# A change to a kernel

A Trainium2 kernel in raw Bass. Each change is traced through the code before it is run; then its result is given, and at the end why.

## The inputs

From the reference program:

~~~python
D_MODEL = 1024
BATCH = 1
SEQ = 256
DEPTH = 1
N_META = 16
GDN_HEADS = 8
GDN_DK = 128
GDN_DV = 128
CONV_WIDTH = 4
CHUNK = 64
ATT_HEADS = 8
ATT_KV_HEADS = 2
ATT_HD = 128
ATT_GROUP = ATT_HEADS // ATT_KV_HEADS
IDX_HEADS = 8
IDX_HD = 64
TOPK_MAX = 256
Q_BLOCK = 128
ROPE_THETA = 10000.0
D_FF = 4 * D_MODEL
EPS = 1e-6
GDN_QK_W = GDN_HEADS * GDN_DK
GDN_V_W = GDN_HEADS * GDN_DV
ATT_Q_W = ATT_HEADS * ATT_HD
ATT_KV_W = ATT_KV_HEADS * ATT_HD
SPLITS = (GDN_QK_W, GDN_QK_W, GDN_V_W, GDN_V_W, GDN_HEADS, GDN_HEADS,
          ATT_Q_W, ATT_KV_W, ATT_KV_W, IDX_HEADS * IDX_HD, IDX_HD, IDX_HEADS,
          D_MODEL, D_MODEL)
N_IN = sum(SPLITS)
DEPTH_2 = 2
N_A_LAYERS = DEPTH_2 // 2
N_B_LAYERS = DEPTH_2 - N_A_LAYERS
RET_HEADS = 4
RET_QK_DIM = D_MODEL // RET_HEADS
RET_V_DIM = 2 * RET_QK_DIM
RET_CHUNK = 128
DIFF_HEAD_DIM = 64
DIFF_HEADS = D_MODEL // (2 * DIFF_HEAD_DIM)
D_FF_2 = ((8 * D_MODEL // 3 + 127) // 128) * 128
CONV_WIDTH_2 = 3
ROPE_BASE = 10000.0
def setup_inputs(seed=0):
    out = dict(first_inputs(seed))
    for name, value in second_inputs(seed + 1).items():
        if name != "x":
            out[name + "_2"] = value
    return out
def setup_inputs(seed=0):
    import zlib
    import numpy as np
    out = dict(_drawn_inputs(seed))
    spreads = {}
    factors = {'post_mlp_norm': 2.693,
     'a_norm_post_2': 4.49,
     'kv_norm_2': 5.011,
     'b_norm_pre_2': 7.735,
     'b_norm_post_2': 63.671,
     'b_subln_2': 58.531,
     'ffn_norm_pre_2': 2.99,
     'ffn_norm_post_2': 4.402,
     'ffn_conv_b_2': 3.004}
    for name, (base, spread) in spreads.items():
        noise = np.random.default_rng([zlib.crc32(name.encode()), seed]).standard_normal(out[name].shape)
        drawn = base * np.exp(spread * noise) if base else spread * noise
        out[name] = __import__('jax').numpy.asarray(drawn.astype(out[name].dtype))
    for name, factor in factors.items():
        out[name] = (out[name] * factor).astype(out[name].dtype)
    return out
~~~

## The kernel

This version passes the check below. Parts that the changes do not touch are left out, as marked.

~~~python
import math
from contextlib import ExitStack
import numpy as np
import concourse.bass as bass
from concourse import mybir
F32 = mybir.dt.float32
F32R = mybir.dt.float32r
ALU = mybir.AluOpType
ACT = mybir.ActivationFunctionType
AX = mybir.AxisListType
P = 128
D = 1024
KT = D // P
NCOL = 256
META = 16
SEQ = 256
# ... lines 17 to 24 left out
FT2 = FF2 // P
# ... lines 26 to 28 left out
STREAM = [("small", 1), ("qkv", 12), ("iq", 2), ("av", 1), ("ak", 1), ("aq", 4), ("gb", 4), ("z", 4),
# ... lines 30 to 32 left out
FIRST = {}
_at = 0
for _name, _count in STREAM:
    FIRST[_name] = _at
# ... lines 37 to 84 left out
        self.eng, self.sem, self.n = eng, sem, 0
    def link(self, ins):
        ins.then_inc(self.sem, 1)
        self.n = self.n + 1
        self.eng.wait_ge(self.sem, self.n)
def slots(eng, name, step, body=4, chain=None, links=0, lead=0):
    first, count = FIRST[name], dict(STREAM)[name]
# ... lines 92 to 95 left out
        before = chain.n if chain else 0
# ... lines 97 to 105 left out
def program(nc, stream, params, const1, const2, x_in, x_tok, gains, y_out):
    ctx = ExitStack()
    with ctx:
        base = -(-nc.sbuf_base // 64) * 64
        arena = ctx.enter_context(nc.sbuf_tensor("arena", [P, (nc.sbuf_usable_end - base) // 4 - 32], F32))
        del arena
        def at(name, off, shape, dt=F32):
            return nc.alloc_sbuf_tensor_at(name, shape, dt, offset=base + off)
        RAW_N = 4
        raw = at("raw", 0, [P, RAW_N, KT, NCOL])
        wlo = at("wlo", 0, [P, RAW_N, KT, NCOL], F32R)
        whi = at("whi", 32768, [P, RAW_N, KT, NCOL], F32R)
# ... lines 118 to 125 left out
        eps = nxt("eps", [P, 3])
# ... lines 127 to 142 left out
        ss = nxt("ss", [P, 4])
        bs = nxt("bs", [P, 2])
        rc = nxt("rc", [P, 2])
# ... lines 146 to 155 left out
        HB = PC + 4 * NC1
        h = at("h", HB, [P, KT, T1])
        ht = at("ht", HB, [P, 2, D])
        B = HB + 8704
        xhi = at("xhi", B, [P, KT, T1], F32R)
        xlo = at("xlo", B + 8704, [P, KT, T1], F32R)
# ... lines 162 to 181 left out
        junk = at("junk", B + 92672, [P, D])
# ... lines 183 to 224 left out
        uhi = at("uhi", B + 17408, [P, 32, SEQ], F32R)
        ulo = at("ulo", B + 50176, [P, 32, SEQ], F32R)
# ... lines 227 to 231 left out
        ro = at("ro", B + 72704, [P, 4, 2, 512])
        rss = at("rss", B + 109568, [P, 2, 8])
        rjunk = at("rjunk", B + 110080, [P, 2, 512])
        rt1 = at("rt1", B + 99328, [P, 2, SEQ])
        rt2 = at("rt2", B + 101376, [P, 2, SEQ])
# ... lines 237 to 242 stand in the diff
        fy = at("fy", B + 70656, [P, 2, 2, SEQ])
        fs = at("fs", B + 66560, [P, 2, SEQ])
# ... lines 245 to 249 left out
        dv = at("dv", B + 50176, [P, 2, 1024])
# ... lines 251 to 262 left out
        PS = [ctx.enter_context(nc.psum_tensor(f"lin{n}", [P, 2, 512], F32)) for n in range(2)]
        AUX = [ctx.enter_context(nc.psum_tensor(f"aux{n}", [P, 512], F32)) for n in range(4)]
        def sem(name):
            return ctx.enter_context(nc.semaphore(name))
        w_loaded = [sem(f"w_loaded{r}") for r in range(RAW_N)]
        hi_ready = sem("hi_ready")
        lo_ready = sem("lo_ready")
        slot_done = sem("slot_done")
        pair_free = [sem(f"pair_free{n}") for n in range(2)]
# ... lines 272 to 285 left out
        def S(name):
            if name not in named:
                named[name] = sem(name)
            return named[name]
        filled = [0] * 4
        USE = {}
# ... lines 292 to 295 left out
        def fill(name):
            bank, n = USE[name]
# ... lines 298 to 300 left out
        def is_full(ins, name):
            ins.then_inc(aux_full[USE[name][0]], 1)
        def full(eng, name):
            bank, n = USE[name]
            eng.wait_ge(aux_full[bank], n)
            return AUX[bank]
        def is_free(ins, name):
            ins.then_inc(aux_free[USE[name][0]], 1)
        def pcol(name, n=0, count=1):
            return par[:, PCOL[name] + n:PCOL[name] + n + count]
        def pdyn(name, n, count=1):
# ... lines 312 to 316 left out
        ident = cst("ident")
# ... lines 318 to 356 left out
        for bank, name in ((0, "vt0_0"), (1, "kt0_0"), (2, "vt1_0"), (3, "kt1_0"), (0, "vt1_1"), (1, "kt1_1"),
                           (2, "gb0_0"), (3, "gb1_0"), (0, "gb1_1"), (1, "kk0_0"), (2, "kk1_0"), (3, "qk1_0"),
                           (0, "kk1_1"), (1, "qk1_1")):
# ... lines 360 to 371 left out
        for bank, name in ((2, "r1_0"), (0, "gb2_0"), (1, "gb2_1"), (3, "r1_1")):
# ... lines 373 to 375 left out
        for bank, name in ((2, "kk2_0"), (3, "qk2_0"), (0, "v1_0"), (1, "v1_1"), (2, "kk2_1"), (3, "qk2_1"),
                           (0, "vt2_0"), (1, "vt2_1"), (2, "o1_0"), (3, "s1_0"), (2, "o1_1"), (1, "s1_1")):
# ... lines 378 to 388 left out
        for bank, name in ((0, "v2_0"), (1, "v2_1"), (2, "o2_0"), (3, "o2_1")):
# ... lines 390 to 398 left out
        for hh in range(4):
            use(hh, f"rs{hh}")
        for hh in range(4):
# ... lines 402 to 413 left out
        for bank, name in ((1, "dw0"), (2, "dw1"), (3, "dp2"), (0, "dt6"), (1, "dt7"), (2, "dp3"), (3, "dw2"), (0, "dw3")):
            use(bank, name)
        use_turn("ffn1")
        def load_hi(s0, it):
            if s0 >= NSLOT:
                return
            nc.scalar.wait_ge(w_loaded[s0 % 4], 16 * (s0 // 4 + 1) + 16 * it)
            if s0 >= RAW_N:
                nc.scalar.wait_ge(slot_done, s0 - RAW_N + 1 + 4 * it)
            nc.scalar.copy(whi[:, s0 % 4], raw[:, s0 % 4]).then_inc(hi_ready, 1)
        def load_lo(s0, it):
            if s0 >= NSLOT:
                return
# ... lines 427 to 432 stand in the diff
            if u0 >= 2:
                nc.tensor.wait_ge(pair_free[u0 % 2], u0 // 2 + it * per)
        def mm3(out, s0, kt, cols, hi, lo, start, stop, swap=False):
            wh, wl = whi[:, s0 % 4, kt, cols], wlo[:, s0 % 4, kt, cols]
            if swap:
                trio = ((hi, wh), (hi, wl), (lo, wh))
            else:
                trio = ((wh, hi), (wh, lo), (wl, hi))
            for n, (a, b) in enumerate(trio):
                ins = nc.tensor.matmul(out, a, b, start=start and n == 0, stop=stop and n == 2)
            return ins
        def feature_slot(s0, pair, hi, lo, ready=None):
            T = hi.shape[-1]
            step = 2 if ready else KT
            for k1 in range(0, KT, step):
                if ready:
                    nc.tensor.wait_ge(S(ready), k1 // 2 + 1)
                for t in range(2):
                    for kt in range(k1, k1 + step):
# ... lines 452 to 470 stand in the diff
                ins = mm3(out, s0, kt, cols, hi[:, kt, t0:t0 + m], lo[:, kt, t0:t0 + m], kt == 0, kt == KT - 1,
                          swap=True)
            return ins
        POST = {"wout": "postmix", "down": "postmlp", "ro": "postret", "do": "postdiff", "fd0": "postffn0",
                "fd1": "postffn1"}
# ... lines 476 to 481 stand in the diff
        n = 0
        for name, count in STREAM:
# ... lines 484 to 496 stand in the diff
        def quarters(w, s0):
            return w[:, s0 % 4].rearrange("p (k a) n -> p k (a n)", a=2)
        def part_of(name, j):
# ... lines 500 to 514 stand in the diff
                        pair_in(u, 0, 0)
                    if name == "ro":
                        for t in range(2):
                            after(pe, f"rw{g}_{t}")
# ... lines 519 to 571 stand in the diff
            for c in range(2):
                ins = nc.tensor.transpose(b[:, c * P:c * P + P], rcol[:, c:c + 1].to_broadcast([P, P]), ident)
            is_full(ins, "rstd_" + name)
# ... lines 575 to 585 left out
        def after(eng, name):
            bank, n = USE[name]
            eng.wait_ge(aux_free[bank], n)
        def pair_done(eng, u):
            eng.wait_ge(pair_free[u % 2], u // 2 + 1)
# ... lines 591 to 594 left out
        def _(sp):
# ... lines 596 to 599 left out
            sp.dma_start(raw[:, 0], stream[0]).then_inc(w_loaded[0], 16)
            sp.dma_start(raw[:, 1], stream[1]).then_inc(w_loaded[1], 16)
# ... lines 602 to 604 left out
            for s in range(2, 4):
                sp.dma_start(raw[:, s], stream[s]).then_inc(w_loaded[s], 16)
            sp.dma_start(c1[:, head:NC1], const1[:, head:NC1]).then_inc(c1_in, 16)
            with sp.Fori(1, NSLOT // 4) as it:
                for r in range(4):
                    sp.wait_ge(slot_done, it * 4 + (r - 3))
                    slot = stream[bass.ds(it * 4 + r, 1)].rearrange("o p k n -> (o p) k n")
                    sp.dma_start(raw[:, r], slot).then_inc(w_loaded[r], 16)
            for s in range(NSLOT // 4 * 4, NSLOT):
                sp.wait_ge(slot_done, s - 3)
                sp.dma_start(raw[:, s % 4], stream[s]).then_inc(w_loaded[s % 4], 16)
            sp.wait_ge(S("h_postffn1"), 4)
            sp.dma_start(y_out[:, 0], ht[:, 0]).then_inc(out_done, 16)
            for n in range(2):
                a = slice(n * 512, n * 512 + 512)
                sp.wait_ge(S("h_postffn1"), 7 + 2 * n)
                sp.dma_start(y_out[:, 1, a], ht[:, 1, a]).then_inc(out_done, 16)
            sp.wait_ge(out_done, 48)
        def pool_low(pool, first, end):
            for s in range(first, end):
                pool.wait_ge(lo_ready, s - 1)
                pool.wait_ge(hi_ready, s)
                nc.gpsimd.tensor_tensor(wlo[:, s % 4], raw[:, s % 4], whi[:, s % 4].bitcast(F32), ALU.subtract)\
                    .then_inc(lo_ready, 1)
# ... lines 629 to 631 left out
        def pool_body(pool, own):
# ... lines 633 to 640 left out
            pool.dma_start(ht[:], x_tok).then_inc(S("ht_in"), 16)
# ... lines 642 to 647 left out
            for k in range(2):
                def tail(s0, it, j):
# ... lines 650 to 657 left out
                    nc.gpsimd.tensor_tensor(flo[:, bass.ds(j + 4 * it, 1)], fu[:, s0 % 2].unsqueeze(1),
                                            fhi[:, bass.ds(j + 4 * it, 1)].bitcast(F32), ALU.subtract).then_inc(S("f_lo"), 1)
                slots(pool, f"fu{k}", tail)
                pool.wait_ge(S(["h_postret", "h_postdiff"][k]), 9)
                pool_gain(pool, f"fd{k}")
# ... lines 663 to 684 stand in the diff
                                                   scale=pcol("b_pre", kt))
                    ins.then_inc(S("x2hi"), 1)
# ... lines 687 to 692 stand in the diff
                a = slice(2 * c, 2 * c + 2)
                nc.scalar.copy(xhi[:, a], xf[:, a]).then_inc(S("xhi_mix"), 1)
        def act_layer_out(act, own, name, pre=None):
            tag, group, count = POST[name], GROUP[name], dict(STREAM)[name]
# ... lines 697 to 727 stand in the diff
            act.wait_ge(set_up, 1)
            nc.scalar.activation(gtmp[:, 2, 0, 1:2], eps[:, 0:1], ACT.Sqrt)
            for c in range(4):
# ... lines 731 to 733 left out
                nc.scalar.activation(sq[:, a], h[:, a], ACT.Square).then_inc(S("sq_mix"), 1)
# ... lines 735 to 739 left out
            act.wait_ge(slot_done, 1)
            nc.scalar.copy(ik[:], PS[0][:, 0, 0:T1])
            nc.scalar.copy(smf[0:24], PS[0][0:24, 1, 0:T1]).then_inc(pair_free[0], 1)
            load_hi(3, 0)
            act.wait_ge(par_in, 16)
            def conv(s0, it, j):
                u0 = pair_first["qkv"] + j
                if j % 4 == 0:
                    nc.scalar.activation(gtmp[:, 2, 0, 1:2], eps[:, 0:1], ACT.Silu)
                act.wait_ge(slot_done, s0 + 1 + 4 * it)
                for t in range(2):
                    col = (2 * j + t) * 4 + 3 + it * 32
                    ins = nc.scalar.activation(ctmp[:, u0 % 2, t], PS[u0 % 2][:, t, 0:T1], ACT.Copy,
                                               scale=pdyn("conv", col))
                ins.then_inc(S("conv_tap"), 1)
                load_hi(s0 + 3, it)
                act.wait_ge(pair_free[u0 % 2], u0 // 2 + 1 + 2 * it)
# ... lines 757 to 761 left out
            for name in ("wbg",):
                for j in range(4):
                    act.wait_ge(S("merged"), j + 1)
                    nc.scalar.copy(xhi[:, 2 * j:2 * j + 2, 0:SEQ], merged[:, 2 * j:2 * j + 2]).then_inc(S("mhi"), 1)
                    load_hi(FIRST[name] + j + 3, 0)
            act_layer_out(act, own, "wout", "mlp")
            def up(s0, it, j):
                u0 = pair_first["up"] + j
# ... lines 770 to 1131 left out
        def act_ffn(act, own, k):
# ... lines 1133 to 1135 left out
            def conv(s0, it, j):
                u0 = pair_first[f"fu{k}"] + j
# ... lines 1138 to 1144 left out
                for t in range(2):
                    ins = nc.scalar.activation(ft[:, p, t], fy[:, p, t], ACT.Identity,
                                               scale=pdyn(f"f_conv{k}", (t * FT2 + j) * 3 + 2 + 12 * it),
                                               bias=pdyn(f"f_bias{k}", t * FT2 + j + 4 * it))
# ... lines 1149 to 1155 left out
            last = FT2 - 1
            high((FIRST[f"fu{k}"] + last) % 2, slice(last, FT2), k * FT2 + last, 0)
            act_layer_out(act, own, f"fd{k}", "diff" if k == 0 else None)
        def dve_mix(dve, own):
            dve.wait_ge(gain_in, 16)
            for kt in range(KT):
                if kt % 4 == 0:
                    dve.wait_ge(x_loaded[kt // 4], 16)
                nc.vector.tensor_scalar(xg[:, kt], h[:, kt], pcol("pre_mix", kt), None, ALU.mult).then_inc(S("xg"), 1)
            after(dve, "norm_mix")
            own.link(nc.vector.reciprocal(rstd[:], rstd[:]))
            def low(c):
                dve.wait_ge(S("xhi_mix"), c + 1)
                a = slice(2 * c, 2 * c + 2)
                nc.vector.tensor_tensor(xlo[:, a], xf[:, a], xhi[:, a].bitcast(F32), ALU.subtract)\
                    .then_inc(S("xlo_mix"), 1)
# ... lines 1172 to 1183 left out
        def dve_layer_out(dve, own, name, pre=None):
            tag, group, count = POST[name], GROUP[name], dict(STREAM)[name]
            def gained(u, c, lo, hi, base):
                return nc.vector.tensor_tensor(yt[:, c, base + lo:base + hi], PS[u % 2][:, c, lo:hi],
                                               gp[:, base + lo:base + hi], ALU.mult)
# ... lines 1189 to 1250 stand in the diff
                    for q in range(2):
                        kt = 2 * b + q
                        ins = nc.vector.scalar_tensor_tensor(x2lo[:, kt], k[:, q * SEQ:q * SEQ + SEQ],
                                                             pcol("b_pre", kt), x2hi[:, kt].bitcast(F32), ALU.mult,
                                                             ALU.subtract)
# ... lines 1256 to 1262 stand in the diff
                load_lo(s0 + 3, it)
            slots(nc.vector, name, step)
        def dve_body(dve, own):
# ... lines 1266 to 1272 left out
            def conv(s0, it, j):
                u0 = pair_first["qkv"] + j
# ... lines 1275 to 1284 left out
                ins.then_inc(pair_free[u0 % 2], 1)
# ... lines 1286 to 1556 left out
            def residual(s, g):
                b = full(dve, f"r{s}_{g}")
                after(dve, f"vt{s}_{g}")
                for q in range(4):
                    hh = 4 * g + q
                    p_ = PROBLEMS[s][hh]
                    ins = nc.vector.scalar_tensor_tensor(vbs[s][:, hh], b[:, q * P:q * P + P], kgrow[:, p_:p_ + 1],
                                                         vbs[s][:, hh], ALU.mult, ALU.add)
                is_free(ins, f"r{s}_{g}")
# ... lines 1566 to 1733 left out
            def low(hh):
                for t in range(2):
                    dve.wait_ge(S("rhi"), 2 * hh + t + 1)
                    b = full(dve, f"rw{hh}_{t}")
                    a = slice(4 * hh, 4 * hh + 4)
                    is_free(nc.vector.tensor_tensor(rlo[:, a, t * P:t * P + P], wide(b[:], P),
                                                    rhi[:, a, t * P:t * P + P].bitcast(F32), ALU.subtract), f"rw{hh}_{t}")
# ... lines 1741 to 1893 left out
        def pe_body(pe):
# ... lines 1895 to 2066 left out
            gate_part(11, 0, 4)
            pe_first_level(pe, 1)
# ... lines 2069 to 2079 stand in the diff
                return mkv[:, base // 8 - 1]
            t0 = META + (s - 1) * P
            return qkv[:, base + q, t0:t0 + P]
# ... lines 2083 to 2261 left out
        def pe_head_sums(pe, name, parts, T, heads):
            b = fill(name)
            n = 0
            for src, sem_name, count in parts:
                pe.wait_ge(S(sem_name), count)
# ... lines 2267 to 2272 left out
        def pe_token_slot(name, s0, it, j, hi, lo):
            u0 = pair_first[name] + j
# ... lines 2275 to 2278 left out
            ins.then_inc(slot_done, 1)
        def pe_tokens(pe, name, hi, lo):
            slots(pe, name, lambda s0, it, j: pe_token_slot(name, s0, it, j, hi, lo))
        def pe_second(pe):
            x_hi, x_lo = xhi[:, :, 0:SEQ], xlo[:, :, 0:SEQ]
# ... lines 2284 to 2295 left out
            def product(hh):
# ... lines 2297 to 2299 left out
                banks = [fill(f"ro{hh}_{t}") for t in range(2)]
                ins = nc.tensor.matmul(banks[0][:], rp[:, hh, 0:P], rv[:, hh, 0], start=True, stop=True)
                is_full(ins, f"ro{hh}_0")
# ... lines 2303 to 2309 stand in the diff
                    for e in range(4):
# ... lines 2311 to 2344 stand in the diff
                            ins = mm3(PS[u % 2][:, c, 0:SEQ], s, kt, slice(c * P, c * P + P), xh[:, kt], xl[:, kt], kt == 0,
                                      kt == KT - 1)
                if 1 in halves:
                    ins.then_inc(slot_done, 1)
# ... lines 2349 to 2381 left out
            def heads_turned(n):
# ... lines 2383 to 2385 left out
                    after(pe, f"dp{n}")
                b = fill(f"dw{n}")
# ... lines 2388 to 2394 stand in the diff
                    slot_in(s, 0)
                    if g == 0:
                        pair_in(u, 0, 0)
                    for n in (2 * g, 2 * g + 1):
                        after(pe, f"dw{n}")
                wh, wl = quarters(whi, s), quarters(wlo, s)
                for kt in range(4 * g, 4 * g + 4):
                    xh, xl = (a[:, kt, c * P:c * P + P] for a in (dhi, dlo))
# ... lines 2403 to 2408 stand in the diff
                    ins.then_inc(S("tile_postdiff"), 1)
            project("dv", 0)
# ... lines 2411 to 2442 left out
            weighted(3)
            out_part(1, 0)
# ... lines 2445 to 2458 stand in the diff
            nc.gpsimd.memset(ones[:], 1.0)
            nc.gpsimd.memset(eps[:, 0:1], EPS)
# ... lines 2461 to 2483 left out
def halves_of(w):
    w = np.concatenate([w, np.zeros((-w.shape[0] % 512, D), w.dtype)])
    return w.reshape(-1, 4, P, 2, 512).transpose(3, 0, 2, 1, 4).reshape(-1, P, KT, NCOL)
# ... lines 2487 to 2494 left out
def constants():
# ... lines 2496 to 2499 left out
    c = {"ident": np.eye(P), "window": np.tile(np.arange(32) == 15, (P, 1)), "upper": up, "upper16": up & same16, "ones16": same16,
         "spread": (i[:, None] == i[None, :] % 16), "head": i[:, None] // 16 == np.arange(8)[None, :]}
# ... lines 2502 to 2509 left out
    for tag, dim in (("a", 128), ("i", 64)):
# ... lines 2511 to 2513 left out
        turn = np.zeros((P, P), f)
# ... lines 2515 to 2530 left out
def laid_out(v):
    w = v["w_in"][0]
    at = np.cumsum([0, 1024, 1024, 1024, 1024, 8, 8, 1024, 256, 256, 512, 64, 8, 1024, 1024])
# ... lines 2534 to 2537 left out
    parts = {"small": small, "qkv": w[:, 0:3072], "iq": iq, "av": av, "ak": ak, "aq": aq, "z": gz, "ga": gate_a,
# ... lines 2539 to 2543 left out
    for name, count in STREAM:
        if name[:2] == "fu":
            s = pairs_of(v["ffn_w_up_2"][int(name[2])])
        elif name == "dx":
# ... lines 2548 to 2555 stand in the diff
        made.append(s)
    cols = {"pre_mix": tiles_of(v["pre_mix_norm"][0]),
# ... lines 2558 to 2587 left out
~~~

## The check

Each version is built for the chip and then run in the instruction-level simulator with its race detector on. The run must end, and the outputs must be finite and agree with the reference within bounds. A version can fail by a data race, a semaphore race, a deadlock, NaN or inf, wrong values, a read of memory that it has not written, or a refusal by the build. The simulator fills memory that was never written with NaN and refuses most reads of bytes that still belong to an earlier tile.

## Change 1, to the kernel above

~~~diff
--- before.py
+++ after.py
@@ -237,6 +237,7 @@
         rcs = at("rcs", B + 103424, [P, 2, SEQ])
         rhi = at("rhi", B + 33792, [P, 16, SEQ], F32R)
         rlo = at("rlo", B + 17408, [P, 16, SEQ], F32R)
+        fx = at("fx", B + 115712, [P, 2, SEQ])
         fhi = at("fhi", B + 17408, [P, FT2, SEQ], F32R)
         flo = at("flo", B + 39936, [P, FT2, SEQ], F32R)
         ft = at("ft", B + 62464, [P, 2, 2, SEQ])
@@ -427,6 +428,11 @@
             nc.vector.wait_ge(hi_ready, s0 + 4 * it)
             nc.vector.tensor_tensor(wlo[:, s0 % 4], raw[:, s0 % 4], whi[:, s0 % 4].bitcast(F32),
                                     ALU.subtract).then_inc(lo_ready, 1)
+        def load_lo_half(s0, half):
+            nc.vector.wait_ge(hi_ready, s0)
+            a = slice(4 * half, 4 * half + 4)
+            ins = nc.vector.tensor_tensor(wlo[:, s0 % 4, a], raw[:, s0 % 4, a], whi[:, s0 % 4, a].bitcast(F32), ALU.subtract)
+            ins.then_inc(lo_ready if half else S("lo_head"), 1)
         def slot_in(s0, it):
             nc.tensor.wait_ge(lo_ready, s0 + 4 * it)
         def pair_in(u0, it, per):
@@ -452,19 +458,23 @@
                         ins = mm3(PS[pair][:, t, 0:T], s0, kt, slice(t * P, t * P + P), hi[:, kt], lo[:, kt], kt == 0,
                                   kt == KT - 1)
             return ins
-        def turned_slot(s0, pair, hi, lo, pre):
+        def tile_slot(s0, pair, hi, lo, pre, c, places):
+            a = slice(c * P, c * P + P)
+            out = PS[pair][:, c, SEQ:2 * SEQ] if LAYER_OF[pre] != "dx" else PS[pair][:, c, 0:SEQ]
             for kt in range(KT):
-                nc.tensor.wait_ge(S("xhi_" + pre), kt + 1)
-                for t in range(2):
-                    for n, w in enumerate((whi, wlo)):
-                        nc.tensor.matmul(PS[pair][:, t, 0:SEQ], w[:, s0 % 4, kt, t * P:t * P + P], hi[:, kt],
-                                         start=kt == 0 and n == 0, stop=False)
-                nc.tensor.wait_ge(S("xlo_" + pre), kt + 1)
-                for t in range(2):
-                    ins = nc.tensor.matmul(PS[pair][:, t, 0:SEQ], whi[:, s0 % 4, kt, t * P:t * P + P], lo[:, kt],
-                                           start=False, stop=kt == KT - 1)
-                if kt:
-                    turn_second(pre, kt + 3)
+                nc.tensor.wait_ge(S("xhi"), so_far(pre, 2 * KT, c * KT + kt + 1))
+                for n, w in enumerate((whi, wlo)):
+                    nc.tensor.matmul(out, hi[:, kt, a], w[:, s0 % 4, kt], start=kt == 0 and n == 0, stop=False)
+                nc.tensor.wait_ge(S("xlo"), so_far(pre, 2 * KT, c * KT + kt + 1))
+                ins = nc.tensor.matmul(out, lo[:, kt, a], whi[:, s0 % 4, kt], start=False, stop=kt == KT - 1)
+                for n in places.get(kt, ()):
+                    turn(pre, n, 1)
+            return ins
+        def product_turned(pair, pre):
+            nc.tensor.wait_ge(S("fx"), 2 * TILED.index(pre) + 2)
+            for t in range(2):
+                for c in range(2):
+                    ins = nc.tensor.transpose(PS[pair][:, t, c * P:c * P + P], fx[:, c, t * P:t * P + P], ident)
             return ins
         def token_slot(s0, out, hi, lo, cols, m, t0):
             for kt in range(KT):
@@ -476,6 +486,11 @@
         PRE_GAIN = {"mlp": "pre_mlp", "ret": "a_pre", "ffn0": "f_pre0", "diff": "kv", "ffn1": "f_pre1"}
         TAG_OF = {"mlp": "postmix", "ret": "postmlp", "ffn0": "postret", "diff": "postffn0", "ffn1": "postdiff"}
         H_SECOND = (5, 6, 7, 7, 8, 8, 9, 9)
+        EARLY_TURNS, LATE_TURNS = {5: (0, 1), 6: (2, 3)}, {1: (4, 5), 3: (6, 7)}
+        BOUNDARY = tuple(PRE_GAIN)
+        TILED = [pre for pre in BOUNDARY if pre != "diff"]
+        def so_far(pre, per, n):
+            return BOUNDARY.index(pre) * per + n
         LAYER_OF = {"mlp": "up", "ret": "rq", "ffn0": "fu0", "diff": "dx", "ffn1": "fu1"}
         GROUP = {"wout": 2, "down": 8, "ro": 4, "do": 2, "fd0": 6, "fd1": 6}
         pair_first = {}
@@ -484,13 +499,32 @@
             pair_first[name] = n
             n += count // GROUP.get(name, 1)
         def pe_layer(name, hi, lo, body=4, lead=0, ready=None, pre=None):
+            def tiled(s0, u0):
+                for c in range(2):
+                    tile_slot(s0, u0 % 2, hi, lo, pre, c, (EARLY_TURNS, LATE_TURNS)[c]).then_inc(S("product"), 1)
+            def behind_tiled(s0, u0):
+                nc.tensor.wait_ge(S("lo_head"), so_far(pre, 1, 1))
+                for k0, k1 in ((0, 2), (2, 4), (4, KT)):
+                    if k0 == 4:
+                        slot_in(s0, 0)
+                    for t in range(2):
+                        for kt in range(k0, k1):
+                            ins = mm3(PS[u0 % 2][:, t, 0:SEQ], s0, kt, slice(t * P, t * P + P), hi[:, kt], lo[:, kt],
+                                      kt == 0, kt == KT - 1)
+                    if k0 == 0:
+                        product_turned((u0 - 1) % 2, pre).then_inc(slot_done, 1)
+                        pe_spread(pre)
+                return ins
             def step(s0, it, j):
                 u0 = pair_first[name] + j
+                if pre and j == 1:
+                    pair_in(u0, it, body // 2)
+                    behind_tiled(s0, u0).then_inc(slot_done, 1)
+                    return
                 slot_in(s0, it)
                 pair_in(u0, it, body // 2)
                 if pre and j == 0:
-                    turned_slot(s0, u0 % 2, hi, lo, pre).then_inc(slot_done, 1)
-                    pe_spread(pre)
+                    tiled(s0, u0)
                 else:
                     feature_slot(s0, u0 % 2, hi, lo, ready=ready if j == 0 else None).then_inc(slot_done, 1)
             slots(nc.tensor, name, step, body, lead=lead)
@@ -500,15 +534,17 @@
             if name == "do":
                 return j % 2, j // 2
             return j // GROUP[name], j % GROUP[name]
-        def pe_post_layer(pe, name, hi, lo, ready, kts, count, behind=None):
+        def kt_group(name, half, g):
+            return (5, 0, 1, 2, 3, 4)[g] if name[:2] == "fd" and half else g
+        def pe_post_layer(pe, name, hi, lo, ready, kts, count, behind=None, pre=None):
             tag, group, last = POST[name], GROUP[name], dict(STREAM)[name] - 1
             order = [(j, c) for j in range(last + 1) for c in range(2)]
-            if name[:2] == "fd":
-                order[-4:] = (last - 1, 0), (last, 0), (last - 1, 1), (last, 1)
+            order[-4:] = (last - 1, 0), (last, 0), (last - 1, 1), (last, 1)
             for j, c in order:
                 s, g, half = FIRST[name] + j, j % group, j // group
                 u = pair_first[name] + half
-                end = min(4 * g + 4, kts)
+                first = 4 * kt_group(name, half, g)
+                end = min(first + 4, kts)
                 if c == 0:
                     slot_in(s, 0)
                     if g == 0:
@@ -519,53 +555,47 @@
                     else:
                         pe.wait_ge(S(ready), count(end))
                 wh, wl = quarters(whi, s), quarters(wlo, s)
-                for kt in range(4 * g, end):
+                for kt in range(first, end):
                     xh, xl = (a[:, kt, c * P:c * P + P] for a in (hi, lo))
                     for n, (a, b) in enumerate(((xh, wh), (xh, wl), (xl, wh))):
-                        ins = nc.tensor.matmul(PS[u % 2][:, c], a, b[:, kt - 4 * g], start=kt == 0 and n == 0,
-                                               stop=kt == kts - 1 and n == 2)
+                        ins = nc.tensor.matmul(PS[u % 2][:, c], a, b[:, kt - first],
+                                               start=g == 0 and kt == first and n == 0,
+                                               stop=g == group - 1 and kt == end - 1 and n == 2)
+                    if pre and (j, c, kt) == (last, 1, first):
+                        turn_first(pre)
                 if c:
                     ins.then_inc(slot_done, 1)
                 elif g == group - 1:
                     ins.then_inc(S("tile_" + tag), 1)
                 if behind and j == 0 and c:
                     behind()
-        def turn_place(pre, kt):
-            if pre == "diff":
-                return kt // 2, kt % 2 * SEQ
-            return kt % 4, kt // 4 * SEQ
+        def turn_place(kt):
+            return kt // 2, kt % 2 * SEQ
         def turn(pre, kt, c):
-            bank, at = turn_place(pre, kt)
-            return nc.tensor.transpose(AUX[bank][:, at + c * P:at + c * P + P], ht[:, c, kt * P:kt * P + P], ident)
-        def turn_second(pre, kt):
-            if kt >= KT:
+            bank, at = turn_place(kt)
+            if c:
+                nc.tensor.wait_ge(S("xlo"), so_far(pre, 2 * KT, kt // 2 * 2 + 2))
+            nc.tensor.wait_ge(S("h_" + TAG_OF[pre]), H_SECOND[kt] if c else kt // 2 + 1)
+            ins = nc.tensor.transpose(AUX[bank][:, at + c * P:at + c * P + P], ht[:, c, kt * P:kt * P + P], ident)
+            if kt % 2 == 0:
                 return
-            if pre != "diff" and kt >= 4:
-                nc.tensor.wait_ge(S("xlo_" + pre), kt - 3)
-            nc.tensor.wait_ge(S("h_" + TAG_OF[pre]), H_SECOND[kt])
-            ins = turn(pre, kt, 1)
-            if kt < 4 if pre != "diff" else kt % 2 == 0:
-                ins.then_inc(S("turn_" + pre), 1)
+            if c:
+                is_full(ins, f"turn_{pre}{bank}")
             else:
-                is_full(ins, f"turn_{pre}{turn_place(pre, kt)[0]}")
-        def pe_turn(pe, tag, pre):
+                ins.then_inc(S("turn0"), 1)
+        def turn_first(pre):
             for b in range(4):
                 fill(f"turn_{pre}{b}")
             for kt in range(KT):
-                if kt % 2 == 0:
-                    pe.wait_ge(S("h_" + tag), kt // 2 + 1)
                 turn(pre, kt, 0)
-            for kt in range(KT if pre == "diff" else 4):
-                turn_second(pre, kt)
-        def after_turn(eng, pre, kt):
-            bank = turn_place(pre, kt)[0]
-            if pre != "diff" and kt < 4:
-                eng.wait_ge(S("turn_" + pre), kt + 1)
+        def after_turn(eng, pre, kt, c):
+            if c:
+                full(eng, f"turn_{pre}{kt // 2}")
             else:
-                full(eng, f"turn_{pre}{bank}")
-        def turned_tile(pre, kt):
-            bank, at = turn_place(pre, kt)
-            return AUX[bank][:, at:at + SEQ]
+                eng.wait_ge(S("turn0"), so_far(pre, KT // 2, kt // 2 + 1))
+        def turned_tile(kt, c):
+            bank, at = turn_place(kt)
+            return AUX[bank][:, at + c * P:at + c * P + P]
         def pe_spread(name):
             nc.tensor.wait_ge(S("r_" + name), 1)
             b = fill("rstd_" + name)
@@ -663,22 +693,28 @@
                 if k == 0:
                     pool.wait_ge(S("dn_root"), 1)
                     pool_gain(pool, "do")
+        def act_tile(act, pre, c, kts):
+            for kt in kts:
+                after_turn(act, pre, kt, c)
+                nc.scalar.activation(xhi[:, kt, c * P:c * P + P], turned_tile(kt, c), ACT.Copy,
+                                     scale=pcol(PRE_GAIN[pre], kt)).then_inc(S("xhi"), 1)
         def act_pre(act, own, pre):
             def squares(c):
                 return nc.scalar.activation(yt[:, c], ht[:, c], ACT.Square, accum_out=s2[:, c:c + 1])
-            act.wait_ge(S("h_" + TAG_OF[pre]), 4)
             squares(0)
-            for kt in range(KT):
-                after_turn(act, pre, kt)
-                nc.scalar.activation(xhi[:, kt, 0:SEQ], turned_tile(pre, kt), ACT.Copy, scale=pcol(PRE_GAIN[pre], kt))\
-                    .then_inc(S("xhi_" + pre), 1)
+            act_tile(act, pre, 1, range(0, 4))
+            if pre != "diff":
+                act.wait_ge(S("product"), 2 * TILED.index(pre) + 1)
+                u = pair_first[LAYER_OF[pre]]
+                nc.scalar.copy(fx[:, 0], PS[u % 2][:, 0, SEQ:2 * SEQ]).then_inc(S("fx"), 1)
+            act_tile(act, pre, 1, range(4, KT))
             own.link(squares(1))
             nc.scalar.activation(rcol[:], s2[:], ACT.Sqrt, scale=1.0 / D, bias=eps[:, 0:1]).then_inc(S("root_" + pre), 1)
             load_hi(FIRST[LAYER_OF[pre]] + 2, 0)
             if pre == "diff":
                 for b in range(4):
                     k = AUX[USE[f"turn_{pre}{b}"][0]]
-                    act.wait_ge(S("xlo_" + pre), 2 * b + 2)
+                    act.wait_ge(S("xlo"), so_far(pre, 2 * KT, KT + 2 * b + 2))
                     for q in range(2):
                         kt = 2 * b + q
                         ins = nc.scalar.activation(x2hi[:, kt], k[:, q * SEQ:q * SEQ + SEQ], ACT.Copy,
@@ -687,6 +723,13 @@
                 return
             k = full(act, "rstd_" + pre)
             is_free(nc.scalar.copy(rstd[:, 0:SEQ], k[:, 0:SEQ]), "rstd_" + pre)
+        def finished(name, j):
+            half, g = part_of(name, j)
+            if name == "do":
+                return ((0, 0), (1, 0), (0, 1), (1, 1)) if j == 3 else ()
+            return ((half, 0), (half, 1)) if g == GROUP[name] - 1 else ()
+        def squares_count(name, half, c):
+            return (2 * c + half if name == "do" else 2 * half + c) + 1
         def act_high_mix(act):
             for c in range(4):
                 act.wait_ge(S("xf_mix"), c + 1)
@@ -697,31 +740,29 @@
             if name != "do":
                 nc.scalar.activation(gtmp[:, 2, 0, 1:2], eps[:, 0:1], ACT.Sqrt)
             for j in range(count):
-                s = FIRST[name] + j
-                half, g = part_of(name, j)
-                u = pair_first[name] + half
-                if g == group - 1:
-                    for c in range(2):
-                        if c:
-                            act.wait_ge(slot_done, s + 1)
-                        else:
-                            act.wait_ge(S("tile_" + tag), half + 1)
-                        n = 2 * half + c
-                        nc.scalar.activation(junk[:, c * 512:c * 512 + 512], PS[u % 2][:, c], ACT.Square, accum_out=ss[:, n:n + 1])\
-                            .then_inc(S("ss_" + tag), 1)
-                        if half:
-                            act.wait_ge(S("ss_" + tag), n + 1)
-                            nc.scalar.activation(rc[:, c:c + 1], ss[:, n:n + 1], ACT.Sqrt, scale=1.0 / D,
-                                                 bias=bs[:, c:c + 1]).then_inc(S("root_" + tag), 1)
-                        if c == 0 and name == "do" and half == 0:
-                            load_hi(s + 3, 0)
-                        if c == 0 and name == "fd0" and half:
-                            load_hi(s + 2, 0)
-                    if half == 0:
-                        act.wait_ge(S("ss_" + tag), 2)
-                        own.link(nc.scalar.activation(bs[:], ss[:, 0:2], ACT.Identity, scale=1.0 / D, bias=eps[:, 0:1]))
-                if j < count - 1 and not (name == "do" and j % 2 == 0) and not (name == "fd0" and j == count - 2):
-                    load_hi(s + 3, 0)
+                for half, c in finished(name, j):
+                    if half and c and pre:
+                        act_tile(act, pre, 0, range(KT))
+                    u = pair_first[name] + half
+                    if c:
+                        s = FIRST[name] + (j - 1 + half if name == "do" else j)
+                        act.wait_ge(slot_done, s + 1)
+                    else:
+                        act.wait_ge(S("tile_" + tag), half + 1)
+                    n = 2 * half + c
+                    nc.scalar.activation(junk[:, c * 512:c * 512 + 512], PS[u % 2][:, c], ACT.Square,
+                                         accum_out=ss[:, n:n + 1]).then_inc(S("ss_" + tag), 1)
+                    act.wait_ge(S("ss_" + tag), squares_count(name, half, c))
+                    if half:
+                        nc.scalar.activation(rc[:, c:c + 1], ss[:, n:n + 1], ACT.Sqrt, scale=1.0 / D,
+                                             bias=bs[:, c:c + 1]).then_inc(S("root_" + tag), 1)
+                        if c == 0:
+                            load_hi(FIRST[name] + count + 1, 0)
+                    else:
+                        own.link(nc.scalar.activation(bs[:, c:c + 1], ss[:, n:n + 1], ACT.Identity, scale=1.0 / D,
+                                                      bias=eps[:, 0:1]))
+                if j < count - 2 and not (name == "do" and j % 2 == 0):
+                    load_hi(FIRST[name] + j + 3, 0)
             if pre:
                 act_pre(act, own, pre)
         def act_body(act, own):
@@ -1189,62 +1230,70 @@
             def residual(c, lo, hi):
                 nc.vector.scalar_tensor_tensor(ht[:, c, lo:hi], yt[:, c, lo:hi], rc[:, c:c + 1], ht[:, c, lo:hi],
                                                ALU.mult, ALU.add).then_inc(S("h_" + tag), 1)
-            def low(kt):
-                dve.wait_ge(S("xhi_" + pre), kt // 2 * 2 + 2 if pre == "diff" else kt + 1)
-                nc.vector.scalar_tensor_tensor(xlo[:, kt, 0:SEQ], turned_tile(pre, kt), pcol(PRE_GAIN[pre], kt),
-                                               xhi[:, kt, 0:SEQ].bitcast(F32), ALU.mult, ALU.subtract)\
-                    .then_inc(S("xlo_" + pre), 1)
+            def low(kt, c):
+                dve.wait_ge(S("xhi"), so_far(pre, 2 * KT, c * KT + kt // 2 * 2 + 2))
+                a = slice(c * P, c * P + P)
+                nc.vector.scalar_tensor_tensor(xlo[:, kt, a], turned_tile(kt, c), pcol(PRE_GAIN[pre], kt),
+                                               xhi[:, kt, a].bitcast(F32), ALU.mult, ALU.subtract)\
+                    .then_inc(S("xlo"), 1)
+            def first_tile(u):
+                own.link(gained(u, 0, 0, 512, 512))
+                dve.wait_ge(S("root_" + tag), 1)
+                own.link(nc.vector.reciprocal(rc[:, 0:1], rc[:, 0:1]))
+                for b in range(4):
+                    residual(0, 256 * b, 256 * b + 256)
+                if pre:
+                    load_lo_half(FIRST[name] + count + 1, 0)
+            def second_tile(u):
+                gained(u, 1, 0, 256, 512)
+                dve.wait_ge(S("root_" + tag), 2)
+                own.link(nc.vector.reciprocal(rc[:, 1:2], rc[:, 1:2]))
+                residual(1, 0, 128)
+                residual(1, 128, 256)
+                residual(1, 256, 512)
+                gained(u, 1, 256, 512, 512).then_inc(pair_free[u % 2], 1)
+                pair_done(dve, u)
+                for b in (2, 3):
+                    if pre:
+                        low(2 * b - 4, 1)
+                        low(2 * b - 3, 1)
+                    residual(1, 256 * b, 256 * b + 256)
             for j in range(count):
-                s = FIRST[name] + j
-                half, g = part_of(name, j)
-                u = pair_first[name] + half
-                if g == group - 1:
-                    base = half * 512
-                    if half == 0:
+                for half, c in finished(name, j):
+                    u = pair_first[name] + half
+                    if (half, c) == (0, 0):
                         dve.wait_ge(S("gain_" + tag), 16)
                         dve.wait_ge(S("ht_in"), 16)
-                    dve.wait_ge(S("ss_" + tag), 2 * half + 1)
-                    own.link(gained(u, 0, 0, 512, base))
+                    if (half, c) == (1, 1) and pre:
+                        for kt in range(KT):
+                            low(kt, 0)
+                    dve.wait_ge(S("ss_" + tag), squares_count(name, half, c))
                     if half:
-                        dve.wait_ge(S("root_" + tag), 1)
-                        own.link(nc.vector.reciprocal(rc[:, 0:1], rc[:, 0:1]))
-                        for b in range(4):
-                            residual(0, 256 * b, 256 * b + 256)
-                    if name == "do" and half == 0:
-                        load_lo(s + 3, 0)
-                    dve.wait_ge(S("ss_" + tag), 2 * half + 2)
-                    if half == 0:
-                        gained(u, 1, 0, 512, base).then_inc(pair_free[u % 2], 1)
+                        (first_tile, second_tile)[c](u)
+                    elif c:
+                        gained(u, 1, 0, 512, 0).then_inc(pair_free[u % 2], 1)
                         pair_done(dve, u)
                     else:
-                        gained(u, 1, 0, 256, base)
-                        dve.wait_ge(S("root_" + tag), 2)
-                        own.link(nc.vector.reciprocal(rc[:, 1:2], rc[:, 1:2]))
-                        residual(1, 0, 128)
-                        residual(1, 128, 256)
-                        residual(1, 256, 512)
-                        gained(u, 1, 256, 512, base).then_inc(pair_free[u % 2], 1)
-                        pair_done(dve, u)
-                        for b in (2, 3):
-                            if pre and pre != "diff":
-                                low(2 * b - 4)
-                                low(2 * b - 3)
-                            residual(1, 256 * b, 256 * b + 256)
-                if (j < count - 2 or (j < count - 1 and name not in ("fd0", "do"))) and (name != "do" or j):
-                    load_lo(s + 3, 0)
+                        own.link(gained(u, 0, 0, 512, 0))
+                if j < count - 2 and (name != "do" or j):
+                    load_lo(FIRST[name] + j + 3, 0)
             if not pre:
                 return
-            for kt in range(0 if pre == "diff" else 4, KT):
-                low(kt)
+            for kt in range(4, KT):
+                low(kt, 1)
+            load_lo_half(FIRST[name] + count + 1, 1)
+            if pre != "diff":
+                u = pair_first[LAYER_OF[pre]]
+                dve.wait_ge(S("product"), 2 * TILED.index(pre) + 2)
+                nc.vector.tensor_copy(fx[:, 1], PS[u % 2][:, 1, SEQ:2 * SEQ]).then_inc(S("fx"), 1)
             dve.wait_ge(S("root_" + pre), 1)
             nc.vector.reciprocal(rcol[:], rcol[:]).then_inc(S("r_" + pre), 1)
+            dve.wait_ge(S("xlo"), so_far(pre, 2 * KT, 2 * KT))
             if pre != "diff":
-                dve.wait_ge(S("xlo_" + pre), KT)
                 for b in range(4):
                     is_free(nc.vector.tensor_scalar(top8[:, b:b + 1], ones[:, 0:1], 1.0, None, ALU.mult), f"turn_{pre}{b}")
-            if pre == "diff":
-                load_lo(s + 2, 0)
-                load_lo(s + 3, 0)
+            else:
+                load_lo(FIRST["dx"] + 2, 0)
                 for b in range(4):
                     dve.wait_ge(S("x2hi"), b + 1)
                     k = AUX[USE[f"turn_{pre}{b}"][0]]
@@ -1256,7 +1305,7 @@
                     is_free(ins, f"turn_{pre}{b}")
                 return
             if pre[:3] != "ffn":
-                load_lo(s + 3, 0)
+                load_lo(FIRST[name] + count + 2, 0)
             after(dve, "rstd_" + pre)
         def dve_idle_layer(name):
             def step(s0, it, j):
@@ -2069,11 +2118,9 @@
             gate_part(11, 4, 8)
             pe_gdn(pe)
             pe_layer("wbg", ghi, glo, ready="nglo")
-            pe_post_layer(pe, "wout", xhi, xlo, "mlo", KT, lambda end: end // 2)
-            pe_turn(pe, "postmix", "mlp")
+            pe_post_layer(pe, "wout", xhi, xlo, "mlo", KT, lambda end: end // 2, pre="mlp")
             pe_layer("up", xhi[:, :, 0:SEQ], xlo[:, :, 0:SEQ], lead=4, pre="mlp")
-            pe_post_layer(pe, "down", uhi, ulo, "ulo", 32, lambda end: end // 2)
-            pe_turn(pe, "postmlp", "ret")
+            pe_post_layer(pe, "down", uhi, ulo, "ulo", 32, lambda end: end // 2, pre="ret")
             pe_second(pe)
         def feat(s, base, q):
             if s == 0:
@@ -2303,7 +2350,7 @@
                 nc.tensor.matmul(banks[1][:], rp[:, hh, P:SEQ], rv[:, hh, 0], start=True, stop=False)
                 ins = nc.tensor.matmul(banks[1][:], rp[:, hh, SEQ:384], rv[:, hh, 1], start=False, stop=True)
                 is_full(ins, f"ro{hh}_1")
-            def turn(hh):
+            def heads_back(hh):
                 for t in range(2):
                     after(pe, f"ro{hh}_{t}")
                     b = fill(f"rw{hh}_{t}")
@@ -2311,34 +2358,34 @@
                         ins = nc.tensor.transpose(b[:, e * P:e * P + P], ro[:, hh, t, e * P:e * P + P], ident)
                     is_full(ins, f"rw{hh}_{t}")
             todo = {"gate": lambda j: pe_token_slot("rg", FIRST["rg"] + j, 0, j, x_hi, x_lo), "product": product,
-                    "turn": turn}
+                    "turn": heads_back}
             for name, n in RETENTION:
                 if name in todo:
                     todo[name](n)
-            pe_post_layer(pe, "ro", rhi, rlo, None, 16, None, behind=lambda: turn(3))
-            pe_turn(pe, "postret", "ffn0")
+            pe_post_layer(pe, "ro", rhi, rlo, None, 16, None, behind=lambda: heads_back(3), pre="ffn0")
             pe_ffn(pe, 0)
-            pe_turn(pe, "postffn0", "diff")
             def project(name, j, halves=(0, 1)):
                 i = DIFF.index((name, j))
                 s, u = FIRST["dx"] + i, pair_first["dx"] + i
                 if 0 in halves:
-                    slot_in(s, 0)
+                    if i == 1:
+                        pe.wait_ge(S("lo_head"), so_far("diff", 1, 1))
+                    else:
+                        slot_in(s, 0)
                     pair_in(u, 0, 0)
+                    if i == 0:
+                        for c in halves:
+                            ins = tile_slot(s, u % 2, x_hi, x_lo, "diff", c, (EARLY_TURNS, LATE_TURNS)[c])
+                        ins.then_inc(slot_done, 1)
+                        return
                     if name == "dq":
                         pe.wait_ge(aux_free[USE["turn_diff3"][0]], USE["turn_diff3"][1])
                 xh, xl = (x2hi, x2lo) if name == "dq" else (x_hi, x_lo)
                 for c in halves:
                     for kt in range(KT):
-                        if i == 0 and c == 0:
-                            pe.wait_ge(S("xhi_diff"), kt + 1)
-                            for n, w in enumerate((whi, wlo)):
-                                nc.tensor.matmul(PS[u % 2][:, 0, 0:NCOL], xh[:, kt, 0:P], w[:, s % 4, kt, 0:NCOL],
-                                                 start=kt == 0 and n == 0, stop=False)
-                            pe.wait_ge(S("xlo_diff"), kt + 1)
-                            nc.tensor.matmul(PS[u % 2][:, 0, 0:NCOL], xl[:, kt, 0:P], whi[:, s % 4, kt, 0:NCOL],
-                                             start=False, stop=kt == KT - 1)
-                        elif name == "dv":
+                        if i == 1 and kt == 4:
+                            slot_in(s, 0)
+                        if name == "dv":
                             ins = mm3(PS[u % 2][:, c, 0:NCOL], s, kt, slice(0, NCOL), xh[:, kt, c * P:c * P + P],
                                       xl[:, kt, c * P:c * P + P], kt == 0, kt == KT - 1, swap=True)
                         else:
@@ -2388,7 +2435,7 @@
                 for q in range(4):
                     ins = nc.tensor.transpose(b[:, q * P:q * P + P], dn[:, n, q], ident)
                 is_full(ins, f"dw{n}")
-            def out_part(j, c):
+            def out_part(j, c, turns=False):
                 half, g = part_of("do", j)
                 s, u = FIRST["do"] + j, pair_first["do"] + half
                 if c == 0:
@@ -2403,6 +2450,8 @@
                     for n, (a, b) in enumerate(((xh, wh), (xh, wl), (xl, wh))):
                         ins = nc.tensor.matmul(PS[u % 2][:, c], a, b[:, kt - 4 * g], start=kt == 0 and n == 0,
                                                stop=kt == KT - 1 and n == 2)
+                    if turns and kt == 4:
+                        turn_first("ffn1")
                 if c:
                     ins.then_inc(slot_done, 1)
                 elif g:
@@ -2445,14 +2494,13 @@
             heads_turned(2)
             heads_turned(3)
             out_part(1, 1)
-            for j in (2, 3):
-                out_part(j, 0)
-                out_part(j, 1)
-            pe_turn(pe, "postdiff", "ffn1")
+            for c in range(2):
+                out_part(2, c)
+                out_part(3, c, turns=c == 1)
             pe_ffn(pe, 1)
         def pe_ffn(pe, k):
             pe_layer(f"fu{k}", xhi[:, :, 0:SEQ], xlo[:, :, 0:SEQ], lead=2, pre=f"ffn{k}")
-            pe_post_layer(pe, f"fd{k}", fhi, flo, "f_lo", FT2, lambda end: FT2 * k + end)
+            pe_post_layer(pe, f"fd{k}", fhi, flo, "f_lo", FT2, lambda end: FT2 * k + end, pre=None if k else "diff")
         @block.gpsimd
         def _(pool):
             own = Chain(pool, pool_own)
@@ -2548,8 +2596,10 @@
             s = mixed_of(kv[:, 0:1024], v["b_w_q_2"][0], kv[:, 1024:2048])
         elif name == "do":
             s = turned_halves_of(parts[name])
-        elif name in ("wout", "down", "ro", "fd0", "fd1"):
+        elif name in ("wout", "down", "ro"):
             s = halves_of(parts[name])
+        elif name in ("fd0", "fd1"):
+            s = halves_of(parts[name])[[*range(6), 11, *range(6, 11)]]
         else:
             s = slots_of(parts[name])
         assert s.shape[0] == count, (name, s.shape, count)
~~~

### Trace

1. The hunks in order.
- New buffer `fx` [P, 2, 256] at `B + 115712`.
- `load_lo_half`: `wlo` is written in two halves, counted on `lo_head` and `lo_ready`.
- `tile_slot` and `product_turned` replace `turned_slot`, with global semaphores `xhi`, `xlo`, `fx`, `product`.
- `EARLY_TURNS`, `LATE_TURNS`, `so_far`, `TILED`.
- `pe_layer`: j = 0 runs `tiled`, j = 1 runs `behind_tiled`.
- `pe_post_layer`: last four steps reordered for every layer, `kt_group`, `turn_first`.
- `turn_place` is always `kt // 2`; new semaphore `turn0`.
- `act_tile`, `act_pre`, `act_layer_out`, `finished`, `squares_count`.
- `dve_layer_out` rewritten around `low(kt, c)`.
- PE callers: `pe_turn` removed, `project`, `out_part` reordered.
- Host: `fd` slots permuted.

2. `fx` space. It spans `B + 115712` to `B + 117760`, 2048 bytes. The highest printed neighbour, `rjunk`, ends at 110080 + 4096 = 114176. Other buffers and `PC` are left out, so neither overlap nor total can be formed.

3. Counts at the boundary wout → mlp (index 0). PE `turn_first` issues 8 transposes and increments `turn0` on odd kt, giving 4. ACT `act_tile(c=0)` waits `turn0 >= kt // 2 + 1` and raises `xhi` to 8. DVE `low(kt, 0)` waits `xhi` 2, 2, 4, 4, 6, 6, 8, 8 and raises `xlo` to 8. The c = 1 round raises both to 16. The last boundary, ffn1 (index 4), runs from 64 to 80. Each semaphore has one incrementing engine and each boundary adds 16, diff included.

4. Cycle? `turn_first` sits in (last, 1) after kt = first and waits `h_postmix` 1..4. Those come from `first_tile`, behind `ss >= 3`, behind `tile_postmix >= 2`, which PE gives at (last, 0), earlier in the new order. Closed. In `tile_slot` c = 0, turns 0..3 wait `h` 5, 6, 7, 7, which DVE gives before `low(0, 1)`. In c = 1, turns 4, 5 wait `h >= 8` after kt = 1; DVE issues `low(0,1)`, `low(1,1)`, then residual 8. Turns 6, 7 wait 9, issued after `low(3, 1)`. PE's kt = 4 wait on `xhi >= 13` follows turn 5, which ACT needs. No cycle forms.

5. AUX banks. `turn(kt, 1)` waits `xlo >= kt // 2 * 2 + 2`, so both c = 0 reads of that bank by DVE, and through `xhi` those by ACT, are complete. DVE reads a bank only after ACT's two copies from it. In the c = 1 round both readers sit behind `full`, raised on the odd transpose. No two engines share a bank.

6. PS banks. `tiled` writes `PS[u][:, c, 256:512]`, which is bank c. ACT copies bank 0 after `product >= 1` while PE writes bank 1. DVE copies bank 1 after `product >= 2`. `product_turned` writes both banks only after `fx >= 2 * index + 2`, the full count of the two incrementers. Closed by that wait.

7. `xhi` and `xlo` as operands of wout. The call is `pe_post_layer(pe, "wout", xhi, xlo, ...)`. ACT now writes `xhi[:, kt, 0:128]` while (last, 1) still runs. Those matmuls read `a[:, kt, P:2P]`, disjoint columns. The c = 0 readers precede the transposes on PE, and the Trainium skill, "TensorE: Matmul & The Clock Gate", states that matmuls complete in program order, so `turn0` covers them. The c = 1 writes follow `full`, later still.

8. Weight loads for wout, count 4, F = `FIRST["wout"]`. ACT: j = 0, 1 load F+3, F+4; (1,0) loads F+5; `act_pre` loads `FIRST["up"] + 2`. DVE: F+3, F+4, halves of F+5, then F+6. The sequence has no gap. `load_hi(F+5)` waits `slot_done >= F+2`, met at j = 1. For "do": ACT j = 1 loads F+4 and (1,0) loads F+5. `lo_ready` for F+5 arrives with the second half; `behind_tiled` waits `lo_head` for kt 0..3 and `slot_in` for kt 4..7. F+6 overwrites the ring place of F+2, freed by `slot_done >= F+3` at (last-1, 1). `slot_done` for up j = 0 is raised inside j = 1, before j = 1's own, so order holds.

9. "do" order. PE: (2,0), (3,0), (2,1), (3,1), which finish (half, c) = (0,0), (1,0), (0,1), (1,1). `squares_count` gives 1, 2, 3, 4. `tile_postdiff` reaches 1 then 2; `slot_done` waits are F+3 and F+4. All match. `bs[:, c]` is linked before its use as bias.

10. `fd` permutation. FT2 = 22; second half groups run 5, 0..4, and the host list puts slot 11 first. Group 5 covers kt 20, 21; `start` is at g = 0, kt = 20 and `stop` at g = 5, kt = 19. The `f_lo` wait of 22 was already met in the first half. Consistent.

11. Removed wait in `act_pre`: `act.wait_ge(S("h_" + ...), 4)`. `squares(0)` reads `ht[:, 0]` and writes `yt[:, 0]`. ACT earlier waited `turn0 >= 4`, raised after PE's wait on `h >= 4`; the chain closes it. `squares(1)` follows `full` of bank 3, behind `h >= 9`.

12. Same-engine neighbours of `s2`. `squares(0)` accumulates into `s2[:, 0]`, and `own.link(squares(1))` precedes the Sqrt as before. The link's increment is on a later ACT instruction, and the Trainium skill, "PSUM — Partial Sum Buffer", calls the ScalarE queue strict FIFO.

13. `junk` and `ss`. Every square now waits its own `ss_` count, so writes to `junk` halves are ordered. Closed.

14. `gained(u, 1, 0, 256, 512)` writes `yt[:, 1, 512:768]` and is covered by the following `own.link`. `low(kt, 0)` before it touches `xlo` only.

15. Diff boundary. ACT's `x2hi` copies read the whole of bank b after `xlo >= base + 8 + 2b + 2`, when DVE has left that bank. DVE's later reads wait `x2hi >= b + 1`. `project` i = 1 waits `lo_head >= 4`, the diff index plus one. `DIFF` is left out; `tile_slot` yields token layout, which fits the "dv" slot that is called first.

16. `fx` reuse. The next boundary's ACT write follows `product`, raised by PE after the earlier transposes that read `fx`. The transposes take fp32 `fx` with `ident`, like the `ht` transposes. `lead` is 4 for up and 2 for fu, so j = 0, 1 can be static; the call for "rq" and the body of `slots` are left out.

17. `wlo` halves. `load_lo_half` half 0 writes kt 0..3 and half 1 kt 4..7, disjoint, each after `hi_ready >= s0`.

18. Weighing. No printed line gives a certain fault. The riskiest new accesses are the transposes into `PS`, closed by the `fx` wait, and the c = 1 turns, closed by the `xlo` wait in `turn`. Open points are the unseen neighbours of `fx` and the unseen consumers of the first slot. The forecast is a pass, with a data race as the likeliest alternative.

Verdict before the run: it passes the check (chance of passing: 62 in 100).

### Result

The version passed the check. It also gave the right result on a Trainium2 chip.

## Why change 1 passed

A near version failed with a data race:

~~~text
PsumBankConflict: PSUM bank conflict (core 0): Activation READ(aux0) and the earlier PE WRITE(aux0) both use PSUM bank 4, partitions 0-31, and nothing orders them: the earlier instruction is PE instruction #2547 and engine Activation is only synchronized with PE instructions through #2543.
Prior Instruction I-7755 :  PE Matmult wait:S[h_postmix]>=3 out=[dt.float32@aux0_set+256:[[512, 128], [1, 128]]] in=[dt.float32@c1_77_set:[[3080, 128], [1, 128]], dt.float32@ht_80_set+512:[[2048, 128], [1, 128]]] start_tensor_calc=True stop_tensor_calc=True is_transpose=True tile_size=(128, 128) tile_position=(0, 0)  update:S[turn0]++1
[cut]
~~~

From that version to this one (the hunks that bear on the fault; 2 others are left out):

~~~diff
--- before.py
+++ after.py
@@ -570,18 +570,18 @@
                 if behind and j == 0 and c:
                     behind()
-        def turn_place(pre, kt):
-            if pre == "diff":
-                return kt // 2, kt % 2 * SEQ
-            return kt % 4, kt // 4 * SEQ
-        def last_of_bank(pre, kt):
-            return kt % 2 == 1 if pre == "diff" else kt >= 4
+        def turn_place(kt):
+            return kt // 2, kt % 2 * SEQ
         def turn(pre, kt, c):
-            bank, at = turn_place(pre, kt)
+            bank, at = turn_place(kt)
+            if c:
+                nc.tensor.wait_ge(S("xlo"), so_far(pre, 2 * KT, kt // 2 * 2 + 2))
             nc.tensor.wait_ge(S("h_" + TAG_OF[pre]), H_SECOND[kt] if c else kt // 2 + 1)
             ins = nc.tensor.transpose(AUX[bank][:, at + c * P:at + c * P + P], ht[:, c, kt * P:kt * P + P], ident)
-            if c and last_of_bank(pre, kt):
+            if kt % 2 == 0:
+                return
+            if c:
                 is_full(ins, f"turn_{pre}{bank}")
             else:
-                ins.then_inc(S(f"turn{c}"), 1)
+                ins.then_inc(S("turn0"), 1)
         def turn_first(pre):
             for b in range(4):
@@ -590,12 +590,10 @@
                 turn(pre, kt, 0)
         def after_turn(eng, pre, kt, c):
-            if c and last_of_bank(pre, kt):
-                full(eng, f"turn_{pre}{turn_place(pre, kt)[0]}")
-            elif c:
-                eng.wait_ge(S("turn1"), so_far(pre, 4, kt // 2 + 1 if pre == "diff" else kt + 1))
+            if c:
+                full(eng, f"turn_{pre}{kt // 2}")
             else:
-                eng.wait_ge(S("turn0"), so_far(pre, KT, kt + 1))
-        def turned_tile(pre, kt, c):
-            bank, at = turn_place(pre, kt)
+                eng.wait_ge(S("turn0"), so_far(pre, KT // 2, kt // 2 + 1))
+        def turned_tile(kt, c):
+            bank, at = turn_place(kt)
             return AUX[bank][:, at + c * P:at + c * P + P]
         def pe_spread(name):
~~~

The tightest place is the first round of transposes into `AUX`. The rule comes from the Trainium skill, "PSUM — Partial Sum Buffer", and the message agrees with it: two engines may not use one bank and quadrant unordered, even on disjoint columns.

The near version placed tiles by `kt % 4, kt // 4 * SEQ`, so `aux0` received kt = 0 and kt = 4. Every first-round transpose raised `turn0`, and ACT waited for `kt + 1`. I-7755 is the kt = 4 transpose: input `ht` +512, output `aux0` +256, wait `h_postmix >= 3` from `kt // 2 + 1`. The reader's line is cut from the message, but the waits single out the kt = 0 copy in `act_tile`: the kt = 4 copy waits `turn0 >= 5`, which I-7755 itself raises. It is synchronized through #2543, four instructions before #2547, which fits kt = 0 against kt = 4.

This version returns `kt // 2, kt % 2 * SEQ`, so bank b holds kt = 2b and 2b + 1. `if kt % 2 == 0: return` leaves the increment to the odd transpose, and `after_turn` waits `turn0 >= kt // 2 + 1` above the boundary's base. ACT enters a bank only after both first-round writes are complete. The second-round writes wait `xlo >= kt // 2 * 2 + 2`, when the readers have left, and second-round reads wait on `full`.

The trace in hindsight. Steps 3 and 5 decided it. Step 3 recorded `turn0` on odd kt and ACT's wait `kt // 2 + 1`, but no step tested those as the guard for ACT's first-round read against PE's second write, and step 18 named other accesses as riskiest.

Step 14 is false in "touches `xlo` only": `low` writes only `xlo` but also reads `AUX`, `xhi` and a `pcol` scalar. The other numbers recount correctly.

Steps 2, 8, 10, 15 and 16 rested on left-out lines: the neighbours of `fx`, the `STREAM` counts and order, `FF2`, `DIFF`, `slots` and the "rq" call. The pass and the chip result show no harm from `fx`'s place or the first slot's consumers.

To carry over. When a reader starts on PSUM tiles before the whole series of transposes has finished, list which kt share each bank. Check that the reader's wait covers every write of that round to the bank, and that the next round's writes wait for the readers, even where the columns are disjoint.
